# A change to a kernel

A Trainium2 kernel in raw Bass. Each change is traced through the code before it is run; then its result is given, and at the end why.

## The inputs

From the reference program:

~~~python
D_MODEL = 2048
BATCH = 1
SEQ = 256
DEPTH = 2
N_A_LAYERS = max(DEPTH // 2, 1)
N_B_LAYERS = DEPTH - N_A_LAYERS
SSM_EXPAND = 2
D_INNER = SSM_EXPAND * D_MODEL
SSM_HEAD_DIM = 64
SSM_HEADS = D_INNER // SSM_HEAD_DIM
SSM_GROUPS = 8
D_STATE = 128
D_CONV = 4
CHUNK = 128
GN = SSM_GROUPS * D_STATE
CONV_DIM = D_INNER + 2 * GN
D_IN_PROJ = D_INNER + CONV_DIM + SSM_HEADS
ATT_HEAD_DIM = 64
ATT_HEADS = D_MODEL // ATT_HEAD_DIM
KV_HEADS = 4
Q_PER_KV = ATT_HEADS // KV_HEADS
Q_WIDTH = ATT_HEADS * ATT_HEAD_DIM
KV_WIDTH = KV_HEADS * ATT_HEAD_DIM
WINDOW = 128
ROT_DIM = ATT_HEAD_DIM // 4
ROPE_THETA = 500000.0
ALPHA = (2.0 * DEPTH) ** 0.25
BETA = (8.0 * DEPTH) ** -0.25
EPS = 1e-5
DEPTH_2 = 1
N_MIXERS = 2
GRID_W = 64
NA_HEADS = 16
NA_HEAD_DIM = D_MODEL // NA_HEADS
WIN_H = 8
WIN_W = 16
ML_PROJ_FACTOR = 2
ML_INNER = ML_PROJ_FACTOR * D_MODEL
ML_HEADS = 4
ML_HEAD_DIM = ML_INNER // ML_HEADS
ML_QKV_BLOCK = 4
ML_CONV_K = 4
ML_CHUNK = 64
MLP_HIDDEN = 4 * D_MODEL
def setup_inputs(seed=0):
    out = dict(first_inputs(seed))
    for name, value in second_inputs(seed + 1).items():
        if name != "x":
            out[name + "_2"] = value
    return out
def setup_inputs(seed=0):
    import zlib
    import numpy as np
    out = dict(_drawn_inputs(seed))
    spreads = {}
    factors = {'a_conv_b': 5.252,
     'a_norm_w': 7.383,
     'kv_b': 8.0,
     'b_q_bias': 8.0,
     'b_sinks': 8.0,
     'norm_mix_2': 7.775,
     'norm_mlp_2': 9.415,
     'na_q_gain_2': 8.0,
     'na_k_gain_2': 8.0,
     'na_rel_bias_2': 2.903}
    for name, (base, spread) in spreads.items():
        noise = np.random.default_rng([zlib.crc32(name.encode()), seed]).standard_normal(out[name].shape)
        drawn = base * np.exp(spread * noise) if base else spread * noise
        out[name] = __import__('jax').numpy.asarray(drawn.astype(out[name].dtype))
    for name, factor in factors.items():
        out[name] = (out[name] * factor).astype(out[name].dtype)
    return out
~~~

## The kernel

This version passes the check below. Parts that the changes do not touch are left out, as marked.

~~~python
from contextlib import ExitStack
import numpy as np
import concourse.bass as bass
from concourse import mybir
F32 = mybir.dt.float32
F32R = mybir.dt.float32r
I32 = mybir.dt.int32
ALU = mybir.AluOpType
ACT = mybir.ActivationFunctionType
AX_X = mybir.AxisListType.X
P = 128
T = 256
TT = T // P
D = 2048
KT = D // P
PANEL = 512
LINE = 4 * PANEL
NB = PANEL // P
RING = 4
UPP = KT // 2
ENTRY_AHEAD = 3
NEG = -1e30
INNER = 2 * D
HD = 64
SSM_HEADS = INNER // HD
GROUPS = 8
HPG = SSM_HEADS // GROUPS
# ... lines 28 to 40 left out
RMS_EPS = 1e-6
# ... lines 42 to 55 left out
NH = 16
ND = D // NH
GW = 64
ROWS = T // GW
WW, WH = 16, 8
NA_SCALE = ND ** -0.5
BW = 2 * WW - 1
PADW = 2 * GW
DIAGS = 2 * ROWS - 1
KEPT_DIAGS = DIAGS - 1
HIDDEN = 4 * D
NV_UNITS = D // PANEL * UPP
NSLOTS = NV_UNITS + UPP
TURN_Q, TURN_K = 3, 5
NH_LATE = 3 * NH // 4
# ... lines 71 to 76 stand in the diff
          ("mlp", QUARTERS * 8, UPP)]
UNIT0, u = {}, 0
for name, panels, per in PHASES:
    UNIT0[name] = u
    u += panels * per
UNITS = u
class Steps:
    def __init__(self, sem):
        self.sem, self.n, self.dyn = sem, 0, 0
    def done(self, ins):
        ins.then_inc(self.sem, 1)
        self.n += 1
        return self.n + self.dyn
    def wait(self, eng, value):
        eng.wait_ge(self.sem, value)
    def enter(self, i, per):
        self.saved = (self.n, self.dyn, per)
        self.dyn = self.dyn + i * per
    def leave(self, times):
        n, dyn, per = self.saved
        assert self.n - n == per, (self.n - n, per)
        self.n, self.dyn = n + per * times, dyn
SMALL = 14
def program(nc, xT, x, pos, conv_w, conv_b, dt_bias, a_log, d_skip, norm_w, w_in, w_out, kv_w, kv_b, b_in,
# ... lines 101 to 103 left out
    with es:
        sems = {}
        def S(name):
            if name not in sems:
                sems[name] = es.enter_context(nc.semaphore(name))
            return sems[name]
        cursor = [16512]
        def place(name, shape, dt=F32, at=None):
            size = 4 * int(np.prod(shape[1:]))
            size = (size + 31) // 32 * 32
            if at is None:
                at = cursor[0]
                cursor[0] += size
            assert at + size <= 229344, (name, at, size)
            return nc.alloc_sbuf_tensor_at(name, list(shape), dt, offset=at)
# ... lines 119 to 123 left out
        nhalf = place("nhalf", [P, TT * NH])
# ... lines 125 to 140 left out
        var = place("var", [P, TT])
# ... lines 142 to 144 left out
        cs = place("cs", [P, 2, TT, HALF])
        snk = place("snk", [P, AH])
        nsnk = place("nsnk", [P, AH])
        qg = place("qg", [P, 1])
        kg = place("kg", [P, 1])
        halfpi = place("halfpi", [P, 1])
# ... lines 151 to 156 stand in the diff
        R = cursor[0]
        cursor[0] = xtok_at
        xc = place("xc", [P, 2, 2, PANEL])
        zs = place("zs", [P, NB, T])
        CBs = place("CBs", [P, 2, 3 * P])
        assert cursor[0] <= R
        cursor[0] = R
        xbc = place("xbc", [P, CONV_TILES, T])
        yl = place("yl", [P, XS_TILES, T], F32R, at=R)
        yh_at = cursor[0]
# ... lines 167 to 192 left out
        assert cursor[0] <= 229344
        cursor[0] = R
        qt = place("qt", [P, TT, D])
# ... lines 196 to 198 left out
        kd = place("kd", [P, TT, KVH, 2, HD])
        qT = place("qT", [P, AH // 2, T])
        kT = place("kT", [P, KVH, T])
        Pm = place("Pm", [P, 2, 3 * P])
        PTm = place("PTm", [P, 2, 3 * P])
        qbias = place("qbias", [P, D])
# ... lines 205 to 210 stand in the diff
        rs = place("rs", [P, AH, 2])
        esk = place("esk", [P, AH, 2])
        rden = place("rden", [P, AH, 2])
        assert cursor[0] <= 229344, cursor[0]
        cursor[0] = R
        nqt = place("nqt", [P, TT, D])
        nkt = place("nkt", [P, TT, D])
        bias = place("bias", [P, NH, KEPT_DIAGS * GW])
        junk = place("junk", [P, TT, D], at=cursor[0])
# ... lines 220 to 226 stand in the diff
        nrs = place("nrs", [P, 2, TT, NH])
        nmax = place("nmax", [P, 2, TT])
        nsum = place("nsum", [P, 2, TT])
        nrec = place("nrec", [P, 2, TT])
        assert cursor[0] <= 229344, cursor[0]
        nP = place("nP", [P, 2, TT, T], at=R + 16384)
        nPT = place("nPT", [P, 2, TT, T], at=R + 16384 + 4096)
        oraw = [place(f"oraw{n}", [P, 2, T], at=R + 16384 + 8192 + 2048 * n if n < 4 else nsq_at + 2048 * (n - 4))
                for n in range(NH_LATE // 2)]
        cursor[0] = R + 16384 + 32768
# ... lines 237 to 240 left out
        assert cursor[0] <= 229344, cursor[0]
        ps = es.enter_context(nc.psum_tensor("ps", [P, 8, PANEL], F32))
        bias_dram = nc.dram_tensor("bias_scratch", [DIAGS * NH, GW, PADW], F32, kind="Internal").ap()
        cum_dram = nc.dram_tensor("cum_scratch", [SSM_HEADS, T], F32, kind="Internal").ap()
        def tile(t, n, k=1):
            if isinstance(n, int):
# ... lines 247 to 252 left out
        def load_unit(sp, u, dyn, src):
            if u >= RING:
                sp.wait_ge(S("lo_ready"), u + 1 - RING + dyn * 8)
            sp.dma_start(raw[:, u % RING], src).then_inc(S(f"landed{u % RING}"), 16)
        def split_hi(act, u, dyn):
            act.wait_ge(S(f"landed{u % RING}"), 16 * (u // RING + 1) + dyn * (16 * 8 // RING))
            if u >= RING:
                act.wait_ge(S("unit_done"), u + 1 - RING + dyn * 8)
            act.activation(whi[:, u % RING], raw[:, u % RING], ACT.Copy).then_inc(S("hi_ready"), 1)
        def split_lo(dve, u, dyn):
            dve.wait_ge(S("hi_ready"), u + 1 + dyn * 8)
            dve.tensor_tensor(wlo[:, u % RING], raw[:, u % RING], whi[:, u % RING].bitcast(F32),
                              ALU.subtract).then_inc(S("lo_ready"), 1)
        def feature_unit(pe, u, dyn, c, bank, ah, al):
# ... lines 267 to 276 left out
            last.then_inc(S("unit_done"), 1)
        def token_unit(pe, u, dyn, c, bank, ah, al, kts):
# ... lines 279 to 288 left out
            last.then_inc(S("unit_done"), 1)
        def token_tail(pe, u, c, bank, ah, al, kts):
            pe.wait_ge(S("lo_ready"), u + 2)
            for m in range(TT):
                o = ps[:, bank + m, :]
                for e in range(2):
# ... lines 295 to 301 left out
                    if m == TT - 1:
                        last.then_inc(S("unit_done"), 1)
                if m == 0:
                    last.then_inc(S("first_rows_done"), 1)
        XBC, Z, OUT, KV, Q, GATE = (UNIT0[n] for n in ("xbc", "z", "out", "kv", "q", "gate"))
        WO, NQ, NK, NV, NO, MLP = (UNIT0[n] for n in ("wo", "nq", "nk", "nv", "no", "mlp"))
        END = UNITS
        L_KV, L_Q, L_GATE, L_WO, L_NQ, L_NK, L_NV, L_NO, L_MLP = 0, 1, 5, 9, 13, 17, 21, 25, 29
# ... lines 310 to 312 left out
        def wait(eng, name, value):
            if not isinstance(value, int) or value > 0:
                eng.wait_ge(S(name), value)
        block = es.enter_context(nc.Block())
        @block.sync
        def _(sp):
# ... lines 319 to 330 left out
            def decay_rows(half):
                if half > 1:
                    sp.wait_ge(S("diff_ready"), 2 * (half - 1))
                src = cum_dram[half * HPG // 2:(half + 1) * HPG // 2, :].rearrange("h t -> (h t)")
                dst = cumb[:, half % 2].rearrange("p h t -> p (h t)")
                sp.dma_start(dst, src.rearrange("(a n) -> a n", a=1).to_broadcast([P, HPG // 2 * T]))\
                    .then_inc(S(f"cumb_in{half % 2}"), 16)
# ... lines 338 to 360 left out
            with sp.Fori(0, QUARTERS) as q:
# ... lines 362 to 364 left out
                with sp.Fori(0, 4) as i:
                    for c in range(UPP):
                        rows = w2[bass.ds(q * D + c * 2 * P, 2 * P), bass.ds(i * PANEL, PANEL)]
                        load_unit(sp, MLP + 4 * UPP + c, q * 8 + i, rows.rearrange("(t p) n -> p t n", p=P))
            for i in range(4):
                sp.wait_ge(S("x4_ready"), i + 1)
                sp.dma_start(out[:, i * PANEL:(i + 1) * PANEL].rearrange("(m p) n -> p m n", p=P),
                             xtok[:, :, i * PANEL:(i + 1) * PANEL]).then_inc(S("stored"), 16)
            sp.wait_ge(S("stored"), 64)
        @block.gpsimd
        def _(pool):
# ... lines 376 to 390 left out
            pool.affine_select(out=ident[:], in_=ident[:], compare_op=ALU.not_equal, fill=1.0, base=0,
                               pattern=[[-1, P]], channel_multiplier=1).then_inc(S("ident_ready"), 1)
            g.wait(pool, b)
            for n, op, sign in ((0, ALU.is_ge, -1), (1, ALU.is_gt, 1), (2, ALU.is_ge, -1)):
                v = maskf[:, n * P:(n + 1) * P]
                pool.affine_select(out=v, in_=v, compare_op=op, fill=NEG, base=0, pattern=[[sign, P]],
                                   channel_multiplier=-sign)
            g.wait(pool, c)
            for n in (0, 2):
                v = mask01[:, n * P:(n + 1) * P]
                c = g.done(pool.affine_select(out=v, in_=v, compare_op=ALU.is_ge, fill=0.0, base=0, pattern=[[1, P]],
                                              channel_multiplier=-1))
            g.wait(pool, c)
            g.wait(pool, d)
            d = g.done(pool.affine_select(out=e2[:], in_=e2[:], compare_op=ALU.is_ge, fill=0.0, base=0,
                                          pattern=[[1, P]], channel_multiplier=-HD))
            g.wait(pool, d)
            pool.affine_select(out=e2[:], in_=e2[:], compare_op=ALU.is_ge, fill=0.0, base=HD - 1,
                               pattern=[[-1, P]], channel_multiplier=HD).then_inc(S("const_ready"), 1)
# ... lines 410 to 414 left out
            def group_sums(i):
                pool.wait_ge(S("sq_ready"), i + 1)
                pool.tensor_tensor(zs[:, 0:2, :].rearrange("p a b -> p (a b)"), zs[:, 0:2, :].rearrange("p a b -> p (a b)"),
                                   zs[:, 2:4, :].rearrange("p a b -> p (a b)"), ALU.add).then_inc(S("sq_half"), 1)
                pool.wait_ge(S("sq_half"), i + 1)
                pool.tensor_tensor(zs[:, 0, :], zs[:, 0, :], zs[:, 1, :], ALU.add).then_inc(S("sq_summed"), 1)
            def group_rstd(i):
                pool.wait_ge(S("ms_read"), i + 1)
                pool.tensor_tensor(rs2[:], ms2[:], nhalf[:, 0:TT], ALU.pow).then_inc(S("rs_ready"), 1)
# ... lines 424 to 427 left out
            for m in range(TT):
                pool.dma_start(xtok[:, m, :], x[m * P:(m + 1) * P, :]).then_inc(S("xtok_in"), 16)
            def ln_rstd(n):
                for m in range(TT):
                    pool.wait_ge(S("mv_ready"), TT * n + m + 1)
                    v = g.done(pool.tensor_scalar_add(var[:, m:m + 1], mv[:, m, 1:2], LN_EPS))
                    g.wait(pool, v)
                    pool.tensor_tensor(rstd[:, m:m + 1], var[:, m:m + 1], nhalf[:, m:m + 1], ALU.pow)\
                        .then_inc(S("rstd_ready"), 1)
            def rms_rstd(n):
                pool.wait_ge(S("ssq_ready"), n + 1)
# ... lines 439 to 445 stand in the diff
                    pool.tensor_tensor(rsq[:], rsq[:], rsq[:], ALU.mult).then_inc(S("rsq_ready"), 1)
            ln_rstd(0)
            pool.wait_ge(S("unit_done"), KV)
# ... lines 449 to 515 stand in the diff
            a = Steps(S("act_step"))
            small = ((cw[:], conv_w), (cb[:], conv_b), (nw[:], norm_w), (d2[:], d_skip), (dtb[:], dt_bias),
                     (alog[:], a_log), (gcol[:], ln_gc), (bcol[:], ln_bc), (rcol[:], gains),
                     (qg[:], q_gain), (kg[:], k_gain), (posi[:], pos),
                     (snk[:], sinks.rearrange("(a n) -> a n", a=1).to_broadcast([P, AH])),
                     (wdt[:], w_in[:, INNER + CONV_DIM:INNER + CONV_DIM + SSM_HEADS].rearrange(
                         "(k p) n -> p k n", p=P)))
            def load_small(some):
                for dst, src in some:
                    act.dma_start(dst, src).then_inc(S("small_in"), 16)
            load_small(small[:3])
            for c in range(4):
                act.wait_ge(S(f"x_in{c}"), 16)
                act.activation(xh[:, 4 * c:4 * c + 4, :], xin[:, 4 * c:4 * c + 4, :], ACT.Copy).then_inc(S("xh_ready"), 1)
                split_hi(act, c, 0)
            load_small(small[3:])
            for c in range(RING):
                split_hi(act, RING + c, 0)
            act.wait_ge(S("const_ready"), 1)
            act.wait_ge(S("ident_ready"), 1)
            act.activation(identr[:], ident[:], ACT.Copy)
            act.activation(mask[:], maskf[:], ACT.Copy).then_inc(S("constr_ready"), 1)
            act.wait_ge(S("small_in"), 16 * SMALL)
            act.activation(wdr[:, :, 0:SSM_HEADS], wdt[:], ACT.Copy).then_inc(S("wdh_ready"), 1)
# ... lines 540 to 553 left out
            act.activation(dv["dlo"][:], ps[SSM_HEADS:P, 4, 0:T], ACT.Copy).then_inc(S("dlo_ready"), 1)
# ... lines 555 to 558 left out
            act.activation(dv["nab"][:], dv["nab"][:], ACT.Ln, bias=ones[0:SSM_HEADS]).then_inc(S("ln_ready"), 1)
# ... lines 560 to 565 left out
            act.activation(cs[:, 0], ang[4][:, 1], ACT.Sin, scale=-1.0, bias=halfpi[:]).then_inc(S("cs_ready"), 1)
# ... lines 567 to 569 left out
            def decays(p):
                half = p // 2
                if p % 2 == 0:
                    act.wait_ge(S(f"cumb_in{half % 2}"), 16 * (half // 2 + 1))
                if p > 1:
                    act.wait_ge(S("m_ready"), p - 1)
                for e in range(2):
# ... lines 577 to 579 left out
                    last = act.activation(Dm[:, p % 2, e, T:], row[:, P:T], ACT.Relu, scale=-1.0,
                                          bias=cumc[:, 1, h:h + 1])
# ... lines 582 to 584 left out
                act.activation(v, v, ACT.Exp, scale=-1.0).then_inc(S("exp_done"), 1)
            def gate_rows(g):
                act.wait_ge(S("unit_done"), Z + UPP * (g + 1))
# ... lines 588 to 597 left out
            def output_hi(g):
                act.wait_ge(S("y3_ready"), g + 1)
                act.activation(tile(yh, g * NB, NB), tile(xbc, g * NB, NB), ACT.Copy).then_inc(S("yh_ready"), 1)
# ... lines 601 to 623 left out
            def scaled(prod, kp, gain, shift):
                act.wait_ge(S("xt_mm"), UPP * (prod // 2) + kp + 1)
                wait(act, "x_ready", UPP * prod + kp - 1 if kp > 1 or prod else 0)
                for n in range(2):
                    k = 2 * kp + n
                    last = act.activation(xtmp[:, kp % 2, n, :], ps[:, 4 + kp % 4, n * T:(n + 1) * T], ACT.Identity,
                                          bias=shift[:, k:k + 1], scale=gain[:, k:k + 1])
                last.then_inc(S("xtmp_ready"), 1)
            def entry_panel(first, prod, gain, shift):
                for kp in range(ENTRY_AHEAD):
                    scaled(prod, kp, gain, shift)
                for c in range(UPP):
                    split_hi(act, first + RING + c, 0)
                    if c + ENTRY_AHEAD < UPP:
                        scaled(prod, c + ENTRY_AHEAD, gain, shift)
# ... lines 639 to 645 left out
            def turned(kp):
                act.wait_ge(S("xt_mm"), UPP * 2 + kp + 1)
                for n in range(2):
                    k = 2 * kp + n
                    last = act.activation(xh[:, k, :], ps[:, 4 + kp % 4, n * T:(n + 1) * T], ACT.Copy,
                                          scale=rcol[:, 1, k:k + 1])
                last.then_inc(S("xh_turned"), 1)
            splits(Q, 4)
            def gate_silu(n):
                act.wait_ge(S("unit_done"), GATE + (n + 1) * UPP)
# ... lines 656 to 658 left out
                last.then_inc(S(f"acc_free{par}"), 1)
            def qk_by_feature():
                for n in range(2 + AH // 4):
                    act.wait_ge(S("qk_mm"), n + 1)
                    dst = tile(kT, 2 * n, 2) if n < 2 else tile(qT, 2 * (n - 2), 2)
                    act.activation(dst, ps[:, 4 + n % 4, :], ACT.Copy).then_inc(S("qk_turned"), 1)
            def weights(h):
# ... lines 666 to 672 left out
                act.activation(esk[:, h, :], nm[:, h, :], ACT.Exp, bias=snk[:, h:h + 1]).then_inc(S("p_ready"), 1)
            def output_kept(n):
                act.wait_ge(S("o_done"), 2 * n + 2)
                act.activation(oT[:, n, :], ps[:, 7, (n % 2) * T:(n % 2 + 1) * T], ACT.Copy).then_inc(S("o_read"), 1)
            def gated_hi(n):
                act.wait_ge(S("gated"), n + 1)
                act.activation(tile(xh, 2 * n, 2), tile(oT, 2 * n, 2), ACT.Copy).then_inc(S("og_hi"), 1)
            for j in range(ASLOTS):
                h = j - HEAD0
                split_hi(act, GATE + RING + j, 0)
                if j == HEAD0 - 1:
                    qk_by_feature()
                if j == GATE_UNITS - 1:
                    act.wait_ge(S("unit_done"), WO)
# ... lines 687 to 693 left out
                    gate_silu(j // UPP - 1)
                if j >= GATE_UNITS:
                    for n, at in enumerate(SPLIT_AT):
                        if at == j:
                            gated_hi(n)
            splits(WO + UPP, 3)
# ... lines 700 to 735 stand in the diff
                    act.activation(tile(dst, 2 * n, 2), ps[:, 4 + n % 4, :], ACT.Copy, scale=gain[:])\
                       .then_inc(S("nt_turned"), 1)
# ... lines 738 to 743 stand in the diff
                last.then_inc(S(f"acc_free{par}"), 1)
            def n_exp(h):
                act.wait_ge(S("nmax_ready"), h + 1)
                wait(act, "npt_mm", h - 1)
                wait(act, "nrec_ready", h - 1)
                for m in range(TT):
                    last = act.activation(nP[:, h % 2, m, :], nsb[:, h % 2, m, :], ACT.Exp, bias=nmax[:, h % 2, m:m + 1],
                                          accum_out=nsum[:, h % 2, m:m + 1])
                last.then_inc(S("nsum_ready"), 1)
            def n_weights(h):
                act.wait_ge(S("npt_mm"), h + 1)
                wait(act, "no_mm", h - 1)
                act.activation(nPT[:, h % 2].rearrange("p a b -> p (a b)"), ps[:, 6, :], ACT.Copy)\
                   .then_inc(S("npt_ready"), 1)
            def n_out(h):
                act.wait_ge(S("no_mm"), h + 1)
                src = ps[:, 7, (h % 2) * T:(h % 2 + 1) * T]
                if h < NH_LATE:
                    act.activation(oraw[h // 2][:, h % 2, :], src, ACT.Copy).then_inc(S("no_read"), 1)
                else:
                    act.activation(xh[:, h, :], src, ACT.Copy).then_inc(S("no_hi"), 1)
# ... lines 765 to 768 left out
            for j in range(NSLOTS):
# ... lines 770 to 772 left out
                if j == NV_UNITS - 1:
                    act.wait_ge(S("unit_done"), NO)
# ... lines 775 to 801 left out
            def hidden_panel(q, i, s_):
                for c in range(UPP):
                    split_hi(act, MLP + RING + s_ * UPP + c, q * 8 + i * 2)
                act.wait_ge(S("unit_done"), MLP + (s_ + 1) * UPP + q * (8 * UPP) + i * (2 * UPP))
# ... lines 806 to 813 left out
                act.sem_inc(S(f"acc_free{par}"), 1)
# ... lines 815 to 834 left out
        def _(pe):
            def acc_free(par, k):
                pe.wait_ge(S(f"acc_free{par}"), k + 1)
# ... lines 838 to 966 left out
            def turn(prod, src, first=0, end=UPP):
                for kp in range(first, end):
                    wait(pe, "x_ready", UPP * prod + kp - 3)
# ... lines 970 to 974 left out
                    last.then_inc(S("xt_mm"), 1)
            def token_panels(first, l0, n, prod, tail=False):
                def panel(s_, i, tail=False):
                    par = (l0 + s_) % 2
                    acc_free(par, ACC_BASE[par] + (l0 + s_) // 2 + i)
                    for c in range(UPP):
                        pe.wait_ge(S("x_ready"), UPP * prod + c + 1)
                        if tail and c >= UPP - 2:
                            if c == UPP - 2:
                                pe.wait_ge(S("x_ready"), UPP * prod + UPP)
                                token_tail(pe, first + s_ * UPP + c, c, 2 * par, xh, xl, KT)
                            continue
                        token_unit(pe, first + s_ * UPP + c, i * 2, c, 2 * par, xh, xl, KT)
# ... lines 988 to 999 left out
            def entry_panel(first, l0, prod, before):
                def turned(kp):
                    pe.wait_ge(S("xhat_ready"), before + kp // 2 + 1)
                    turn(prod, xtok, kp, kp + 1)
                par = l0 % 2
                acc_free(par, ACC_BASE[par] + l0 // 2)
                for kp in range(4):
                    turned(kp)
                for c in range(UPP):
                    pe.wait_ge(S("x_ready"), UPP * prod + c + 1)
                    token_unit(pe, first + c, 0, c, 2 * par, xh, xl, KT)
                    if c + 4 < UPP:
                        turned(c + 4)
            entry_panel(KV, L_KV, 0, 0)
            token_panels(Q, L_Q, 4, 0)
            def qk_turn():
                pe.wait_ge(S("rope_done"), 1)
                for n in range(2 + AH // 4):
                    wait(pe, "qk_turned", n - 3)
                    for e in range(2):
                        for m in range(TT):
                            src = kd[:, m, 2 * n + e].rearrange("p a b -> p (a b)") if n < 2 else \
# ... lines 1022 to 1148 left out
            with pe.Fori(0, QUARTERS) as q:
                with pe.Fori(0, 2) as i:
                    for s_ in range(2):
                        par = (L_MLP + s_) % 2
                        acc_free(par, ACC_BASE[par] + (L_MLP + s_) // 2 + q * 4 + i)
                        for c in range(UPP):
                            pe.wait_ge(S("x_ready"), UPP * 4 + c + 1)
# ... lines 1156 to 1164 left out
        def _(dve):
            d = Steps(S("dve_step"))
            dve.sem_inc(S("acc_free0"), 1)
            dve.sem_inc(S("acc_free1"), 1)
# ... lines 1169 to 1184 left out
            def conv(i, par, t0):
                st = [None] * NB
                for k in range(KCONV):
                    for n in range(NB):
                        t = t0 + n
                        src = ps[:, 2 * par + n // 2, (n % 2) * T:(n % 2 + 1) * T]
# ... lines 1191 to 1201 left out
                dve.sem_inc(S(f"acc_free{par}"), 1)
# ... lines 1203 to 1209 left out
            def conv_panel(n, dyn, par, t0, more):
                dve.wait_ge(S("unit_done"), XBC + UPP * (n + 1) + dyn * UPP)
# ... lines 1212 to 1254 left out
            dve.scalar_tensor_tensor(ang[4][:, 1], r2, -1.0, r2, ALU.mult, ALU.max).then_inc(S("ang_ready"), 1)
# ... lines 1256 to 1264 left out
            def states_masked(g):
# ... lines 1266 to 1268 left out
                dve.tensor_tensor(CBs[:, g % 2], ps[:, 2 if g else 7, 0:3 * P], mask01[:], ALU.mult).then_inc(S("cb_read"), 1)
            def inputs_scaled(g, c):
# ... lines 1271 to 1273 left out
                src = ps[:, 6, :].rearrange("p (h d) -> p h d", d=HD)
                scale = dtt[:, c, g * HPG:(g + 1) * HPG].unsqueeze(2).to_broadcast([P, HPG, HD])
                dve.tensor_tensor(xc[:, g % 2, c].rearrange("p (h d) -> p h d", d=HD), src, scale, ALU.mult)\
                   .then_inc(S("xc_ready"), 1)
            def weighted(p):
# ... lines 1279 to 1283 left out
                dve.tensor_tensor(Mm[:, p % 2], Dm[:, p % 2], cb_, ALU.mult).then_inc(S("m_ready"), 1)
            def y_read(p):
                dve.wait_ge(S("y_done"), p + 1)
                v = xbc[:, p, :]
                dve.scalar_tensor_tensor(v, v, dcol[:, p:p + 1], ps[:, 3, (p % 2) * T:(p % 2 + 1) * T],
                                         ALU.mult, ALU.add).then_inc(S("y_read"), 1)
            def gated_rows(g):
# ... lines 1291 to 1293 left out
                dve.tensor_tensor(v, v, zs[:].rearrange("p a b -> p (a b)"), ALU.mult).then_inc(S("y2_ready"), 1)
# ... lines 1295 to 1340 left out
            def residual(i, m, par):
# ... lines 1342 to 1344 left out
                if m == TT - 1:
                    dve.sem_inc(S(f"acc_free{par}"), 1)
# ... lines 1347 to 1350 left out
            def out_panel(i, par, first, last=False):
# ... lines 1352 to 1369 left out
                dve.wait_ge(S("unit_done"), OUT + 2 * UPP * (par + 1) + i * 4 * UPP)
                for m in range(TT):
                    residual(i * 2 + par, m, par)
            def last_rows(n, end, par):
                for m in range(TT):
                    if m == 0:
                        dve.wait_ge(S("first_rows_done"), n + 1)
                    else:
                        dve.wait_ge(S("unit_done"), end)
# ... lines 1379 to 1385 left out
            def xhat(n, m, at):
# ... lines 1387 to 1390 left out
                if m == TT - 1:
                    last.then_inc(S("xhat_ready"), 1)
            def scaled(prod, kp, first):
                dve.wait_ge(S("xtmp_ready"), first + kp + 1)
                src = xtmp[:, kp % 2].rearrange("p a b -> p (a b)")
                s = d.done(dve.tensor_copy(tile(xh, 2 * kp, 2), src))
                d.wait(dve, s)
                dve.tensor_tensor(tile(xl, 2 * kp, 2), src, tile(xh, 2 * kp, 2).bitcast(F32), ALU.subtract)\
                   .then_inc(S("x_ready"), 1)
            def entry_panel(n, first, prod, rows=None):
                for m, at in ((0, 0), (0, 1), (1, 0), (1, 1), (0, 2), (1, 2)):
                    xhat(n, m, at)
                scaled(prod, 0, UPP * n)
                xhat(n, 0, 3)
                xhat(n, 1, 3)
                for kp in range(1, ENTRY_AHEAD):
                    scaled(prod, kp, UPP * n)
                split_lo(dve, first - 1 + RING, 0)
                for c in range(UPP):
                    if c + ENTRY_AHEAD < UPP:
                        scaled(prod, c + ENTRY_AHEAD, UPP * n)
                    split_lo(dve, first + RING + c, 0)
                    if rows and c == UPP - ENTRY_AHEAD:
                        rows()
            entry_panel(0, KV, 0)
            def turned(kp):
# ... lines 1417 to 1422 left out
                last.then_inc(S("x_ready"), 1)
            dve.wait_ge(S("unit_done"), KV + UPP)
            dve.wait_ge(S("kvb_in"), 16)
            for m in range(TT):
                s = d.done(dve.tensor_tensor(kvt[:, m, :], ps[:, m, :], kvbias[:], ALU.add))
            d.wait(dve, s)
            dve.sem_inc(S("acc_free0"), 1)
            dve.wait_ge(S("cs_ready"), 1)
            def rotate(t, heads):
                v = t.rearrange("p m (h d) -> p m h d", d=HD)
                x1, x2 = v[:, :, :, 0:HALF], v[:, :, :, HALF:ROT]
                cos, sin = (cs[:, n].unsqueeze(2).to_broadcast([P, TT, heads, HALF]) for n in range(2))
                a, b, c, e = (rope[n][:, :, 0:heads, :] for n in range(4))
                dve.tensor_tensor(a, x1, cos, ALU.mult)
                dve.tensor_tensor(b, x2, sin, ALU.mult)
                dve.tensor_tensor(c, x2, cos, ALU.mult)
                s = d.done(dve.tensor_tensor(e, x1, sin, ALU.mult))
                d.wait(dve, s)
                dve.tensor_tensor(x1, a, b, ALU.subtract)
                return d.done(dve.tensor_tensor(x2, c, e, ALU.add))
            s = rotate(kvt[:, :, 0:KVH * HD], KVH)
            d.wait(dve, s)
            for m in range(TT):
# ... lines 1446 to 1465 stand in the diff
            s = d.done(dve.tensor_scalar(nsnk[:], snk[:], -1.0, None, ALU.mult))
            d.wait(dve, s)
            def maximum(h):
                dve.wait_ge(S("s_ready"), h + 1)
                b = 4 + h % 2
# ... lines 1471 to 1473 left out
                dve.scalar_tensor_tensor(nm[:, h, :], mx[:, h, :], -SWA_SCALE, nsnk[:, h:h + 1].to_broadcast([P, 2]),
                                         ALU.mult, ALU.min).then_inc(S("nm_ready"), 1)
# ... lines 1476 to 1479 left out
            def scaled_weights(h):
                dve.wait_ge(S("p_ready"), h + 1)
                s = d.done(dve.tensor_tensor(rs[:, h, :], rs[:, h, :], esk[:, h, :], ALU.add))
# ... lines 1483 to 1488 left out
            def gated(n):
                dve.wait_ge(S("o_read"), 2 * n + 2)
                par = (L_GATE + n // 2) % 2
                dve.wait_ge(S(f"acc_free{par}"), 1 + ACC_BASE[par] + (L_GATE + n // 2) // 2 + 1)
                dve.tensor_tensor(tile(oT, 2 * n, 2), tile(oT, 2 * n, 2), tile(gT, 2 * n, 2), ALU.mult)\
                   .then_inc(S("gated"), 1)
            def gated_lo(n):
                dve.wait_ge(S("og_hi"), n + 1)
                dve.tensor_tensor(tile(xl, 2 * n, 2), tile(oT, 2 * n, 2), tile(xh, 2 * n, 2).bitcast(F32),
                                  ALU.subtract).then_inc(S("x_ready"), 1)
            for j in range(ASLOTS):
# ... lines 1500 to 1511 left out
                split_lo(dve, GATE + RING + j, 0)
# ... lines 1513 to 1516 left out
            dve.wait_ge(S("x1_rows"), 1)
            def wo_panel(i, s_, split=True, last=False):
                if split:
                    for c in range(UPP - 1 if last else UPP):
                        split_lo(dve, WO + RING + s_ * UPP + c, i * 2)
                if last:
                    return
                dve.wait_ge(S("unit_done"), WO + (s_ + 1) * UPP + i * (2 * UPP))
                for m in range(TT):
                    residual(i * 2 + s_, m, (L_WO + s_) % 2)
            wo_panel(0, 0, False)
            wo_panel(0, 1)
            wo_panel(1, 0)
            for dst, src in ((g2col, gcol), (b2col, bcol)):
# ... lines 1531 to 1551 stand in the diff
                        s = d.done(dve.tensor_tensor(nsq[:, m], v, v, ALU.mult))
                        d.wait(dve, s)
                        d.done(dve.tensor_reduce(nss[:, n, m, bass.ds(i * (2 * NB) + s_ * NB, NB)],
# ... lines 1555 to 1562 stand in the diff
                        d.enter(i, 4 * TT)
                        panel(i, 0)
# ... lines 1565 to 1573 stand in the diff
                d.wait(dve, s)
                dve.sem_inc(S("n_scaled"), 1)
            head_squares(0, nqt, NQ, L_NQ)
            head_squares(1, nkt, NK, L_NK)
            def shifted(h):
                if h == 0:
# ... lines 1580 to 1582 left out
                for m in range(TT):
                    at = (KEPT_DIAGS - ROWS) * (TT - 1 - m) * GW
                    last = dve.tensor_tensor(nsb[:, h % 2, m], ps[:, 4 + h % 2, m * T:(m + 1) * T],
                                             bias[:, h, at:at + T], ALU.add)
# ... lines 1587 to 1598 left out
            def n_out(h):
# ... lines 1600 to 1603 left out
                if h % 2:
                    dve.wait_ge(S("no_read"), h + 1)
                    dve.sem_inc(S("x_ready"), 1)
            def kept_lo(n):
                dve.wait_ge(S("no_hi"), n + 1)
                dve.tensor_tensor(tile(xl, 2 * n, 2), oraw[n][:].rearrange("p a b -> p (a b)"),
                                  tile(xh, 2 * n, 2).bitcast(F32), ALU.subtract).then_inc(S("x_ready"), 1)
# ... lines 1611 to 1635 left out
            for n in range(D // PANEL):
# ... lines 1637 to 1642 left out
                dve.wait_ge(S("unit_done"), NO + (n + 1) * UPP)
# ... lines 1644 to 1646 left out
                dve.sem_inc(S(f"acc_free{par}"), 1)
                dve.sem_inc(S("x3_ready"), 1)
# ... lines 1649 to 1651 left out
            dve.sem_inc(S("a_ready"), 2)
# ... lines 1653 to 1664 left out
            def down(q, i, s_, final=False):
# ... lines 1666 to 1669 left out
                dve.wait_ge(S("unit_done"), MLP + (5 + s_) * UPP + q * (8 * UPP) + i * (2 * UPP))
# ... lines 1671 to 1675 left out
                dve.sem_inc(S("x4_ready" if final else f"acc_free{par}"), 1)
                if final:
                    dve.sem_inc(S(f"acc_free{par}"), 1)
# ... lines 1679 to 1727 left out
~~~

## The check

Each version is built for the chip and then run in the instruction-level simulator with its race detector on. The run must end, and the outputs must be finite and agree with the reference within bounds. A version can fail by a data race, a semaphore race, a deadlock, NaN or inf, wrong values, a read of memory that it has not written, or a refusal by the build. The simulator fills memory that was never written with NaN and refuses most reads of bytes that still belong to an earlier tile.

## Change 1, to the kernel above

~~~diff
--- before.py
+++ after.py
@@ -71,6 +71,8 @@
 KEPT_AT = {NV_UNITS - 1: (0, 1), NV_UNITS: (2, 3), NV_UNITS + 1: (4, 5)}
 VALUES_AT = [UPP * (h // 4 + 1) + 2 * (h % 4) + 1 if h < NH_LATE else NV_UNITS + 1 + h - NH_LATE for h in range(NH)]
 QUARTERS = HIDDEN // D
+NORM_PIECES = 2 * D // PANEL
+HEADS_KEPT, ROOTS = 4, 4
 PHASES = [("xbc", CONV_DIM // PANEL, UPP), ("z", GROUPS, UPP), ("out", D // PANEL, 2 * UPP), ("kv", 1, UPP),
           ("q", D // PANEL, UPP), ("gate", D // PANEL, UPP), ("wo", D // PANEL, UPP), ("nq", D // PANEL, UPP),
           ("nk", D // PANEL, UPP), ("nv", D // PANEL, UPP), ("no", D // PANEL, UPP),
@@ -151,6 +153,7 @@
         ssq = place("ssq", [P, TT])
         rsq = place("rsq", [P, TT])
         rx = place("rx", [P, TT])
+        rxs = place("rxs", [P, TT])
         align(P * 4)
         xtok_at = cursor[0]
         xtok = place("xtok", [P, TT, D])
@@ -205,6 +208,7 @@
         kvbias = place("kvbias", [P, PANEL])
         rope = [place(f"rope{n}", [P, TT, AH, HALF]) for n in range(4)]
         lnrow = place("lnrow", [P, 2, D])
+        xtmp_at = cursor[0]
         xtmp = place("xtmp", [P, 2, 2, T])
         mx = place("mx", [P, AH, 2])
         nm = place("nm", [P, AH, 2])
@@ -220,7 +224,7 @@
         nqT = place("nqT", [P, NH, T])
         nkT = place("nkT", [P, NH, T])
         nsb = place("nsb", [P, 2, TT, T])
-        nsq_at = cursor[0]
+        nsq_at = cursor[0] = xtmp_at
         nsq = place("nsq", [P, TT, PANEL])
         nss = place("nss", [P, 2, TT, NH])
         nvar = place("nvar", [P, 2, TT, NH])
@@ -439,7 +443,11 @@
                 v = g.done(pool.tensor_scalar(var[:], ssq[:], 1.0 / D, RMS_EPS, ALU.mult, ALU.add))
                 g.wait(pool, v)
                 if n == 0:
-                    pool.tensor_tensor(rx[:], var[:], nhalf[:, 0:TT], ALU.pow).then_inc(S("rx_ready"), 1)
+                    v = g.done(pool.tensor_tensor(rx[:], var[:], nhalf[:, 0:TT], ALU.pow))
+                    g.wait(pool, v)
+                    v = g.done(pool.tensor_tensor(rxs[:], rx[:], rx[:], ALU.mult))
+                    g.wait(pool, v)
+                    pool.tensor_scalar(rxs[:], rxs[:], 1.0 / ND, None, ALU.mult).then_inc(S("rx_ready"), 1)
                 else:
                     v = g.done(pool.tensor_tensor(rsq[:], var[:], nhalf[:, 0:TT], ALU.pow))
                     g.wait(pool, v)
@@ -449,67 +457,64 @@
             pool.dma_start(kvbias[:], kv_b.rearrange("(a n) -> a n", a=1).to_broadcast([P, PANEL]))\
                 .then_inc(S("kvb_in"), 16)
             def norm_rows(layer, first, every, sem):
-                for n in range(2 * D // PANEL):
+                for n in range(NORM_PIECES):
                     pool.wait_ge(S("unit_done"), first + every * n)
                     at = n // 2 * PANEL
                     src = (ln_g, ln_b)[n % 2]
                     pool.dma_start(lnrow[:, n % 2, at:at + PANEL],
-                                   src[layer:layer + 1, at:at + PANEL].to_broadcast([P, PANEL])).then_inc(S(sem), 16)
+                                   src[layer:layer + 1, at:at + PANEL].to_broadcast([P, PANEL])).then_inc(S(f"{sem}{n // 2}"), 16)
             for n in range(D // PANEL):
                 pool.wait_ge(S("unit_done"), KV + 4 + 2 * n)
                 src = q_bias[n * PANEL:(n + 1) * PANEL].rearrange("(a n) -> a n", a=1)
                 pool.dma_start(qbias[:, n * PANEL:(n + 1) * PANEL], src.to_broadcast([P, PANEL]))\
-                    .then_inc(S("qb_in"), 16)
-            norm_rows(0, Q + 4, 2, "ln0_in")
-            pool.wait_ge(S("ln0_in"), 16 * 2 * D // PANEL)
-            pool.wait_ge(S("x_ready"), UPP)
-            for m in range(TT):
-                v = g.done(pool.tensor_tensor(xtok[:, m, :], xtok[:, m, :], lnrow[:, 0, :], ALU.mult))
-            g.wait(pool, v)
-            for m in range(TT):
-                last = pool.tensor_tensor(xtok[:, m, :], xtok[:, m, :], lnrow[:, 1, :], ALU.add)
-            last.then_inc(S("x1_rows"), 1)
+                    .then_inc(S(f"qb_in{n}"), 16)
+            norm_rows(0, Q + 4, 1, "ln0_in")
             pool.wait_ge(S("x1_rows"), 1)
             norm_rows(1, GATE + 2, 4, "ln1_in")
             def neighbour_bias(half, n):
                 src = bass.AP(bias_dram.tensor, (n + 1 - half) * NH * GW * PADW + GW - 1,
                               [[PADW - 1, GW], [GW * PADW, NH], [1, GW]])
                 pool.dma_start(bias[half * GW:(half + 1) * GW, :, n * GW:(n + 1) * GW], src)\
-                    .then_inc(S("bias_in"), 16)
+                    .then_inc(S(f"bias_in{half}"), 16)
+            def columns_kept(half, first):
+                pool.wait_ge(S("nrs_ready" if half else "rx_ready"), 1)
+                pool.wait_ge(S(f"bias_in{half}"), 16 * KEPT_DIAGS)
+                for n in range(NH // HEADS_KEPT):
+                    v = bias[half * GW:(half + 1) * GW, n * HEADS_KEPT:(n + 1) * HEADS_KEPT]\
+                        .rearrange("p h (i c) -> p (h i) c", c=GW)
+                    rows = HEADS_KEPT * KEPT_DIAGS
+                    pool.wait_ge(S("unit_done"), first + 2 * n)
+                    lo = v[:, :, 0:GW - WW]
+                    a = g.done(pool.affine_select(out=lo, in_=lo, compare_op=ALU.is_ge, fill=NEG, base=WW // 2,
+                                                  pattern=[[0, rows], [1, GW - WW]], channel_multiplier=-1))
+                    pool.wait_ge(S("unit_done"), first + 2 * n + 1)
+                    g.wait(pool, a)
+                    hi = v[:, :, WW:]
+                    g.done(pool.affine_select(out=hi, in_=hi, compare_op=ALU.is_ge, fill=NEG, base=WW // 2 - 1 - WW,
+                                              pattern=[[0, rows], [-1, GW - WW]], channel_multiplier=1))
+                g.wait(pool, g.n)
             pool.wait_ge(S("x_ready"), 2 * UPP)
             pool.wait_ge(S("pad_out"), 16)
             for n in range(KEPT_DIAGS):
                 pool.wait_ge(S("unit_done"), WO + UPP + 4 * n)
                 neighbour_bias(0, n)
             ln_rstd(1)
-            pool.wait_ge(S("ln1_in"), 16 * 2 * D // PANEL)
-            pool.wait_ge(S("x_ready"), 3 * UPP)
-            v = g.done(pool.tensor_tensor(xtok[:, 0, :], xtok[:, 0, :], lnrow[:, 0, :], ALU.mult))
-            g.wait(pool, v)
-            pool.tensor_tensor(xtok[:, 0, :], xtok[:, 0, :], lnrow[:, 1, :], ALU.add).then_inc(S("x2_ready"), 1)
+            for n in range(KEPT_DIAGS):
+                pool.wait_ge(S("unit_done"), NQ + UPP + 2 * n)
+                neighbour_bias(1, n)
             rms_rstd(0)
-            for n in range(KEPT_DIAGS):
-                pool.wait_ge(S("unit_done"), NQ + UPP + 4 * n)
-                neighbour_bias(1, n)
-            pool.wait_ge(S("bias_in"), 16 * 2 * KEPT_DIAGS)
-            for at in (0, GW):
-                v = bias[at:at + GW].rearrange("p h (i c) -> p (h i) c", c=GW)
-                n = NH * KEPT_DIAGS
-                lo = v[:, :, 0:GW - WW]
-                a = g.done(pool.affine_select(out=lo, in_=lo, compare_op=ALU.is_ge, fill=NEG, base=WW // 2,
-                                              pattern=[[0, n], [1, GW - WW]], channel_multiplier=-1))
-                g.wait(pool, a)
-                hi = v[:, :, WW:]
-                g.done(pool.affine_select(out=hi, in_=hi, compare_op=ALU.is_ge, fill=NEG, base=WW // 2 - 1 - WW,
-                                          pattern=[[0, n], [-1, GW - WW]], channel_multiplier=1))
-            g.wait(pool, g.n)
+            columns_kept(0, NQ + 3 * UPP)
+            def head_roots(n):
+                pool.wait_ge(S("nvar_ready"), n + 1)
+                for at in range(0, NH, ROOTS):
+                    for m in range(TT):
+                        last = pool.tensor_tensor(nrs[:, n, m, at:at + ROOTS], nvar[:, n, m, at:at + ROOTS],
+                                                  nhalf[:, 0:ROOTS], ALU.pow)
+                last.then_inc(S("nrs_ready"), 1)
+            head_roots(0)
+            columns_kept(1, NK + 2 * UPP)
             pool.sem_inc(S("bias_ready"), 1)
-            for n in range(2):
-                pool.wait_ge(S("nss_ready"), n + 1)
-                v = g.done(pool.tensor_scalar(nvar[:, n], nss[:, n], 1.0 / ND, RMS_EPS, ALU.mult, ALU.add))
-                g.wait(pool, v)
-                pool.tensor_tensor(nrs[:, n], nvar[:, n], nhalf[:, 0:TT * NH].rearrange("p (a b) -> p a b", a=TT),
-                                   ALU.pow).then_inc(S("nrs_ready"), 1)
+            head_roots(1)
             rms_rstd(1)
         @block.scalar
         def _(act):
@@ -700,36 +705,28 @@
             def squares(n):
                 for m in (1, 0):
                     if n == 0:
-                        act.wait_ge(S("x2_ready_1" if m else "x2_ready"), 1)
+                        act.wait_ge(S("x2_ready"), 1)
                     last = act.activation(junk[:, m], xtok[:, m, :], ACT.Square, accum_out=ssq[:, m:m + 1])
                 last.then_inc(S("ssq_ready"), 1)
             act.wait_ge(S("g2_ready"), 2)
             entry_panel(NQ, 2, g2col, b2col)
-            def rows_pair(dst, col0, u0, l0):
-                def body(i, before=None):
-                    for s_ in range(2):
-                        if before and s_ == 0:
-                            before()
-                        else:
-                            for c in range(UPP):
-                                split_hi(act, u0 + RING + s_ * UPP + c, i * 2)
-                        act.wait_ge(S("unit_done"), u0 + (s_ + 1) * UPP + i * (2 * UPP))
-                        par = (l0 + s_) % 2
-                        for m in range(TT):
-                            at = i * (2 * PANEL) + (s_ * PANEL + col0)
-                            v = dst[:, m, at:at + PANEL] if isinstance(at, int) else dst[:, m, bass.ds(at, PANEL)]
-                            last = act.activation(v, ps[:, 2 * par + m, :], ACT.Copy, scale=rx[:, m:m + 1])
-                        last.then_inc(S(f"acc_free{par}"), 1)
-                return body
-            def x2_squares():
-                squares(0)
-                act.wait_ge(S("rx_ready"), 1)
-            body = rows_pair(nqt, 0, NQ, L_NQ)
-            body(0, x2_squares)
-            body(1)
-            body = rows_pair(nkt, 0, NK, L_NK)
-            with act.Fori(0, 2) as i:
-                body(i)
+            def rows(dst, n, u0, l0):
+                act.wait_ge(S("unit_done"), u0 + (n + 1) * UPP)
+                par = (l0 + n) % 2
+                for m in range(TT):
+                    last = act.activation(dst[:, m, n * PANEL:(n + 1) * PANEL], ps[:, 2 * par + m, :], ACT.Copy)
+                last.then_inc(S(f"acc_free{par}"), 1)
+            for n in range(4):
+                if n > 0:
+                    for c in range(UPP):
+                        split_hi(act, NQ + RING + n * UPP + c, 0)
+                rows(nqt, n, NQ, L_NQ)
+                if n == 2:
+                    squares(0)
+            for n in range(4):
+                for c in range(UPP):
+                    split_hi(act, NK + RING + n * UPP + c, 0)
+                rows(nkt, n, NK, L_NK)
             def heads_turned(dst, gain, first):
                 for n in range(NH // 2):
                     act.wait_ge(S("nt_mm"), first + n + 1)
@@ -738,6 +735,7 @@
             def v_rows(n):
                 par = (L_NV + n) % 2
                 act.wait_ge(S("unit_done"), NV + (n + 1) * UPP)
+                act.wait_ge(S("rx_ready"), 1)
                 for m in range(TT):
                     last = act.activation(nqt[:, m, n * PANEL:(n + 1) * PANEL], ps[:, 2 * par + m, :], ACT.Copy,
                                           scale=rx[:, m:m + 1])
@@ -1446,20 +1444,31 @@
                 src = kvt[:, m, 0:KVH * HD].rearrange("p (h d) -> p h d", d=HD).unsqueeze(2)\
                     .to_broadcast([P, KVH, 2, HD])
                 dve.tensor_copy(kd[:, m], src)
-            with dve.Fori(0, 2) as i:
-                d.enter(i, 2 * TT)
-                for s_ in range(2):
-                    par = (L_Q + s_) % 2
-                    for c in range(UPP):
-                        split_lo(dve, Q + RING + s_ * UPP + c, i * 2)
-                    dve.wait_ge(S("unit_done"), Q + (s_ + 1) * UPP + i * (2 * UPP))
-                    dve.wait_ge(S("qb_in"), 16 * D // PANEL)
-                    for m in range(TT):
-                        at = bass.ds(i * (2 * PANEL) + s_ * PANEL, PANEL)
-                        s = d.done(dve.tensor_tensor(qt[:, m, at], ps[:, 2 * par + m, :], qbias[:, at], ALU.add))
+            def norm_row(i, sem, out):
+                at, m, b = i // (2 * TT), i // 2 % TT, i % 2
+                v, w = xtok[:, m, at * PANEL:(at + 1) * PANEL], lnrow[:, b, at * PANEL:(at + 1) * PANEL]
+                dve.wait_ge(S(f"{sem}{at}"), 32)
+                if b:
+                    d.wait(dve, scaled_row[0])
+                s = d.done(dve.tensor_tensor(v, v, w, (ALU.mult, ALU.add)[b]))
+                scaled_row[0] = s
+                if i == 2 * TT * D // PANEL - 1:
                     d.wait(dve, s)
-                    dve.sem_inc(S(f"acc_free{par}"), 1)
-                d.leave(2)
+                    dve.sem_inc(S(out), 1)
+            scaled_row = [None]
+            for n in range(D // PANEL):
+                par = (L_Q + n) % 2
+                for c in range(UPP):
+                    split_lo(dve, Q + RING + n * UPP + c, 0)
+                    if n > 1:
+                        norm_row((n - 2) * UPP + c, "ln0_in", "x1_rows")
+                dve.wait_ge(S("unit_done"), Q + (n + 1) * UPP)
+                dve.wait_ge(S(f"qb_in{n}"), 16)
+                at = slice(n * PANEL, (n + 1) * PANEL)
+                for m in range(TT):
+                    s = d.done(dve.tensor_tensor(qt[:, m, at], ps[:, 2 * par + m, :], qbias[:, at], ALU.add))
+                d.wait(dve, s)
+                dve.sem_inc(S(f"acc_free{par}"), 1)
             s = rotate(qt[:], AH)
             d.wait(dve, s)
             dve.sem_inc(S("rope_done"), 1)
@@ -1531,21 +1540,15 @@
                 dve.tensor_tensor(dst[:], src[:, 1, :], rcol[:, 0, :], ALU.mult).then_inc(S("g2_ready"), 1)
             wo_panel(1, 1, last=True)
             last_rows(1, NQ, (L_WO + 1) % 2)
-            def second_rows():
-                dve.wait_ge(S("ln1_in"), 16 * 2 * D // PANEL)
-                dve.wait_ge(S("xhat_ready"), 2 * D // PANEL)
-                dve.wait_ge(S("xt_mm"), 2 * UPP)
-                s = d.done(dve.tensor_tensor(xtok[:, 1, :], xtok[:, 1, :], lnrow[:, 0, :], ALU.mult))
-                d.wait(dve, s)
-                dve.tensor_tensor(xtok[:, 1, :], xtok[:, 1, :], lnrow[:, 1, :], ALU.add)\
-                   .then_inc(S("x2_ready_1"), 1)
-            entry_panel(1, NQ, 2, second_rows)
+            entry_panel(1, NQ, 2)
             s = d.done(dve.tensor_scalar(qg[:], qg[:], NA_SCALE, None, ALU.mult))
             def head_squares(n, src, u0, l0):
-                def panel(i, s_, split=True):
+                def panel(i, s_, split=True, more=None):
                     par = (l0 + s_) % 2
                     for c in range(UPP if split else 0):
                         split_lo(dve, u0 + RING + s_ * UPP + c, i * 2)
+                        if more:
+                            more(c)
                     dve.wait_ge(S(f"acc_free{par}"), 1 + ACC_BASE[par] + (l0 + s_) // 2 + 1 + i)
                     for m in range(TT):
                         v = src[:, m, bass.ds(i * (2 * PANEL) + s_ * PANEL, PANEL)]
@@ -1555,8 +1558,8 @@
                                                  nsq[:, m].rearrange("p (h d) -> p h d", d=ND), AX_X, ALU.add))
                 if n == 0:
                     panel(0, 0, split=False)
-                    panel(0, 1)
-                    panel(1, 0)
+                    panel(0, 1, more=lambda c: norm_row(c, "ln1_in", "x2_ready"))
+                    panel(1, 0, more=lambda c: norm_row(UPP + c, "ln1_in", "x2_ready"))
                     panel(1, 1)
                 else:
                     with dve.Fori(0, 2) as i:
@@ -1565,9 +1568,15 @@
                         panel(i, 1)
                         d.leave(2)
                 d.wait(dve, d.n)
-                dve.sem_inc(S("nss_ready"), 1)
+                dve.wait_ge(S("rx_ready"), 1)
+                for m in range(TT):
+                    last = dve.tensor_scalar(nvar[:, n, m], nss[:, n, m], rxs[:, m:m + 1], RMS_EPS, ALU.mult, ALU.add)
+                last.then_inc(S("nvar_ready"), 1)
             def scale_heads(n, t):
                 dve.wait_ge(S("nrs_ready"), n + 1)
+                for m in range(TT):
+                    s = d.done(dve.tensor_scalar(nrs[:, n, m], nrs[:, n, m], rx[:, m:m + 1], None, ALU.mult))
+                d.wait(dve, s)
                 for m in range(TT):
                     v = t[:, m, :].rearrange("p (h d) -> p h d", d=ND)
                     s = d.done(dve.tensor_tensor(v, v, nrs[:, n, m, :].unsqueeze(2).to_broadcast([P, NH, ND]), ALU.mult))
~~~

### Trace

1. Hunks in order.
- Constants NORM_PIECES = 2*2048/512 = 8, HEADS_KEPT = ROOTS = 4.
- New `rxs` [P,2], before `align` and `xtok`.
- `xtmp_at` recorded; `nsq` and the small buffers after it move there.
- Pool `rms_rstd(0)`: also makes `rxs` = rx²/ND, then increments `rx_ready`.
- Pool: semaphores split into `ln0_in0..3`, `ln1_in0..3`, `qb_in0..3`, `bias_in0..1`; LN row work on `xtok` removed; `columns_kept` and `head_roots` replace the mask block and variance block.
- Scalar: `rows` copies Q and K raw; `squares(0)` runs after NQ panel 2; `v_rows` waits `rx_ready`.
- Vector: `norm_row` in the Q loop (unrolled) and in `head_squares(0)`; `second_rows` removed; `nvar` computed here; `scale_heads` multiplies `nrs` by `rx`.

2. Space. `rxs` takes 32 bytes, perhaps absorbed by the alignment, otherwise 512. The full total cannot be formed because placement lines are left out. For the new alias, offsets from R: qt 16384; three left-out lines hold kvt, oT, gT by use (4096+16384+16384, inferred), of which oT lies at R on qt's bytes and adds nothing; kd 4096, qT 16384, kT 4096, Pm and PTm 6144, qbias 8192, kvbias 2048, rope 8192. lnrow then starts at 86016 and xtmp at 102400. From xtmp, nsq takes 4096, exactly xtmp's size; nss, nvar, nrs take 768 and three 32-byte buffers follow: 864 in all, inside the 1280 of mx, nm, rs, esk, rden. The neighbour phase therefore ends below the attention phase's own end.

3. Does any neighbour buffer land on live `lnrow`? nqt, nkt, bias end at 57344; junk and nqT end at 73728, nkT at 90112, nsb at 94208. Even with the three unseen buffers at zero size, lnrow would start at 65536, past bias. The old nsq at 94208 lay on lnrow. No overlap while layer 1's rows are used.

4. Is `xtmp` dead when `nsq` is written? `head_squares(0)` first waits on `acc_free`, which the scalar engine increments after `unit_done` NQ+8. The tensor engine reached that after `x_ready` for all eight pairs, and each came from the subtraction that read `xtmp`. Closed. nss, nvar and nrs cover mx, nm and rs, whose users finished before the NQ matmuls.

5. `norm_row` on layer 0. n=2,c=0 gives i=0: at 0, m 0, b 0. i=1: b 1, waits for `scaled_row[0]`, then adds. i=7: at 1, m 1, b 1. n=3,c=7 gives i=15: at 3, m 1, b 1, and 15 = 2*2*4-1, so it waits for its own completion and increments `x1_rows`. Each (at, m) has one multiply then one add, with a wait between. `norm_rows` sends pieces 2k and 2k+1 to `ln0_in{k}`, so 32 is that semaphore's whole total. An intermediate count cannot satisfy it.

6. Can these waits hang? The last piece needs `unit_done` Q+4+7 = Q+11. The vector engine has already waited for Q+16 before i=0. `qb_in{n}` needs at most KV+10. Pool passes both without anything from the vector engine's later work. The splits cover Q+4+8n+c for n 0..3, the same units as the removed Fori. Closed.

7. Removed waits: Pool's `x_ready` UPP guarded `xtok` against the transposes. The new writer has passed `dve.wait_ge(S("unit_done"), KV + UPP)`; the matmuls behind that count follow every `turned(kp)` in the tensor queue, and the Trainium skill's tensor page says matmuls complete in program order. xhat is covered by `xhat_ready`, which the tensor engine awaited first. Readers of x1 wait for `x1_rows`.

8. Refill of `lnrow` for layer 1 begins after Pool's `x1_rows` wait. The increment follows a vector wait on the last add's count, and that counter includes every earlier `norm_row`. No reader is left.

9. `norm_row` on layer 1. panel(0,1) does i=0..7, panel(1,0) does 8..15, so `x2_ready` rises at c=7 of the latter. panel(0,0) already waited for `acc_free` from NQ panel 0, so every transpose of `xtok` for product 2 is finished; this replaces the `xt_mm` and `xhat_ready` waits of `second_rows`. Its DMAs need GATE+30 at most.

10. Does `squares(0)` after rows n=2 make a cycle? Scalar has split NQ+4+16..NQ+4+23 before rows(2). Vector panel(1,0) splits those, needing hi_ready, the earlier `acc_free` and, between the splits, the `ln1_in` loads of step 9. It raises `x2_ready` before waiting for panel 2's `acc_free`, which rows(2) gives before the squares. The squares then raise `ssq_ready`; Pool reaches `rms_rstd(0)` after NQ+18. `rx_ready` releases vector after panel(1,1), which needs scalar rows(3), issued after the squares. No cycle.

11. Scalar split list: entry covers NQ+4..NQ+11, n=1..3 covers NQ+12..NQ+35, then NK+4..NK+35. The removed `body` skipped only the first panel, so the lists agree. Each panel still gives one `acc_free`.

12. Pool order. `columns_kept(0, NQ+24)` waits NQ+24..NQ+31; `head_roots(0)` waits `nvar_ready` 1; `columns_kept(1, NK+16)` waits NK+16..NK+23; `head_roots(1)` waits 2. Vector needs `nrs_ready` only in `scale_heads`; its K squares proceed without it. Each `bias_in` wait is 96 = 16*6, the full total. lo and hi share columns 16..47, and `g.wait(pool, a)` stands between; the heads of different n are disjoint, and `g.wait(pool, g.n)` precedes `bias_ready`.

13. `neighbour_bias(1)` now runs before `rms_rstd(0)`, first at NQ+8. Its region 32768..57344 held attention data dead before WO, and half 0's DMA used those columns earlier. Closed.

14. Operands and first writers. `rx`, then `rxs` square, then in-place scale, each separated by `g.wait`. nvar reads nss after `d.wait(dve, d.n)` and rxs after `rx_ready`, a pointer scalar with an immediate, which the Trainium skill's Vector page permits. `head_roots` covers at 0,4,8,12 for both m; nhalf's first four columns suffice. The increment sits on the last of eight FIFO Pool ops. The in-place `nrs*rx` is waited before use.

15. Values. Raw q gives sum s; normalised variance is rx²·s/128, and nvar = s·rxs + eps. Then q·rx·nvar^-0.5 equals the old result, likewise for K. `v_rows` keeps scale=rx, with its own wait. `d.enter(i, 4*TT)`: two panels of four counted ops equal 8. Closed.

16. Could earlier `rows` writes hurt? nqt lies on qt and oT: qt was last read by the Q transposes, oT by the reads that the WO matmuls waited for, both before `unit_done` NQ+8; nkt is written at NK+8. Any left-out use of a retired semaphore name cannot be judged.

17. No fault found. The riskiest access is `norm_row`'s in-place write of `xtok` in layer 1 in place of guarded `second_rows`; `dve.wait_ge(S(f"acc_free{par}"), ...)` in panel(0,0) closes it. The forecast is a pass, with the unseen space total and left-out lines as the remaining risk.

Verdict before the run: it passes the check (chance of passing: 85 in 100).

### Result

The version passed the check. It also gave the right result on a Trainium2 chip.

## Why change 1 passed

A near version failed with a semaphore race:

~~~text
SemaphoreRace: DVE (I-14828) waits for semaphore $132 qb_in >= 16, which can be met by Pool (I-1262) (incremented it to 16) and also by Pool (I-1268) (incremented it to 64): on hardware the wait may pass after either.
~~~

From that version to this one (the hunks that bear on the fault; 5 others are left out):

~~~diff
--- before.py
+++ after.py
@@ -462,10 +463,10 @@
                     src = (ln_g, ln_b)[n % 2]
                     pool.dma_start(lnrow[:, n % 2, at:at + PANEL],
-                                   src[layer:layer + 1, at:at + PANEL].to_broadcast([P, PANEL])).then_inc(S(sem), 16)
+                                   src[layer:layer + 1, at:at + PANEL].to_broadcast([P, PANEL])).then_inc(S(f"{sem}{n // 2}"), 16)
             for n in range(D // PANEL):
                 pool.wait_ge(S("unit_done"), KV + 4 + 2 * n)
                 src = q_bias[n * PANEL:(n + 1) * PANEL].rearrange("(a n) -> a n", a=1)
                 pool.dma_start(qbias[:, n * PANEL:(n + 1) * PANEL], src.to_broadcast([P, PANEL]))\
-                    .then_inc(S("qb_in"), 16)
+                    .then_inc(S(f"qb_in{n}"), 16)
             norm_rows(0, Q + 4, 1, "ln0_in")
             pool.wait_ge(S("x1_rows"), 1)
@@ -1446,5 +1448,5 @@
                 at, m, b = i // (2 * TT), i // 2 % TT, i % 2
                 v, w = xtok[:, m, at * PANEL:(at + 1) * PANEL], lnrow[:, b, at * PANEL:(at + 1) * PANEL]
-                dve.wait_ge(S(sem), 16 * (2 * at + b + 1))
+                dve.wait_ge(S(f"{sem}{at}"), 32)
                 if b:
                     d.wait(dve, scaled_row[0])
@@ -1462,5 +1464,5 @@
                         norm_row((n - 2) * UPP + c, "ln0_in", "x1_rows")
                 dve.wait_ge(S("unit_done"), Q + (n + 1) * UPP)
-                dve.wait_ge(S("qb_in"), 16 * (n + 1))
+                dve.wait_ge(S(f"qb_in{n}"), 16)
                 at = slice(n * PANEL, (n + 1) * PANEL)
                 for m in range(TT):
~~~

Vector now starts on a piece of `qbias` or `lnrow` without waiting for all pieces, so each early wait must identify its own DMA. The near version waited `16 * (n + 1)` on one `qb_in`. Its message says the wait for 16 can be met by Pool I-1262 (to 16) and by Pool I-1268 (to 64). These are likely the first and last of four 16-count loads; the message does not say which pieces they carry.

The rule, from the message: a wait is refused when it can also be met by an increment that it did not count and that is ordered neither after the wait nor after the increments it counted. The Trainium skill's DMA page gives the reason: the 16 engines finish independently, so two DMAs in flight on one semaphore can fill a count before the earlier one has landed.

Here `.then_inc(S(f"qb_in{n}"), 16)` gives each bias piece its own semaphore, and `dve.wait_ge(S(f"qb_in{n}"), 16)` asks for its whole total. For `lnrow`, `S(f"{sem}{n // 2}")` pairs the gain and shift of one column range, and `dve.wait_ge(S(f"{sem}{at}"), 32)` needs both. The near `norm_row` wait, `16 * (2 * at + b + 1)`, had the same form; the message does not mention it. The kernel before the change shared these semaphores safely because it waited for the complete total: 64 for `qb_in`, 128 for each `ln` semaphore.

The trace in hindsight. The forecast was right. Step 5 decided it for `lnrow`: 32 is the whole total of each `ln0_in{k}`. For `qb_in{n}`, step 6 shows only that the wait cannot hang, since its load needs `unit_done` KV+10 at most; that one load stands behind it, so that 16 is its whole total, the trace does not say. One phrase is false against the code: step 13 calls the attention data dead before WO, but `scores` still reads `qT` and `values` still reads `kvt` in slots with `j >= GATE_UNITS`, beside the first WO matmuls. The step's conclusion holds, because those reads stand before the NQ matmuls in the tensor queue and the half 1 DMAs start only at NQ+8. The simulator's pass agrees with step 10 that `x2_ready`, `ssq_ready` and `rx_ready` form no cycle, and with steps 3, 4 and 8 on the reuse of `xtmp` and `lnrow`. The build accepted the space total that step 2 could not form. Step 2's sizes for kvt, oT and gT were inferred from left-out lines, and steps 13 and 16 lean on attention-phase code only partly printed. The chip's right result was reported separately.

To carry over. When a change makes a consumer start after some of several loads instead of all, check that each wait asks for the full total of a semaphore that only the needed loads increment, or that every other increment of it is ordered after the wait or after the increments that the wait counts; a partial count on a DMA semaphore shared by loads without such an order does not say which load landed.
